# A change to a kernel

A Trainium2 kernel in Tile for eight cores. Each change is traced through the code before it is run; then its result is given, and at the end why.

## The inputs

From the reference program:

~~~python
D_MODEL = 1024
BATCH = 1
SEQ = 512
DEPTH = 2
HEAD_DIM = 64
FOX_HEADS = 8
DIFF_HEADS = 4
DIFF_VDIM = 2 * HEAD_DIM
Q_BLOCK = 128
ROPE_THETA = 10000.0
FOX_W = FOX_HEADS * HEAD_DIM
DIFF_QK_W = DIFF_HEADS * 2 * HEAD_DIM
DIFF_V_W = DIFF_HEADS * DIFF_VDIM
ATTN_IN_W = 3 * FOX_W + FOX_HEADS + 2 * DIFF_QK_W + DIFF_V_W
ATTN_CAT_W = FOX_W + DIFF_V_W
SSM_D_INNER = 2 * D_MODEL
SSM_HEAD_DIM = 64
SSM_HEADS = SSM_D_INNER // SSM_HEAD_DIM
SSM_GROUPS = 8
SSM_STATE = 128
SSM_CONV = 4
SSM_CHUNK = 128
SSM_CONV_DIM = SSM_D_INNER + 2 * SSM_GROUPS * SSM_STATE
SSM_IN_W = SSM_D_INNER + SSM_CONV_DIM + SSM_HEADS
D_FF = ((-(-8 * D_MODEL // 3)) + 255) // 256 * 256
NORM_EPS = 1e-6
GATED_NORM_EPS = 1e-5
N_ATTN_LAYERS = (DEPTH + 1) // 2
N_SSM_LAYERS = DEPTH // 2
kernel_name = "fox_diff_mamba2_hybrid_trunk"
_drawn_inputs = setup_float32
def setup_float32(seed: int = 0) -> dict:
    key = jax.random.key(0)
    k = jax.random.split(key, 20)
    nrm = jax.random.normal
    f32 = jnp.float32
    NA, NM = N_ATTN_LAYERS, N_SSM_LAYERS
    dt0 = jnp.exp(jax.random.uniform(k[11], (NM, SSM_HEADS), f32, math.log(1e-3), math.log(1e-1)))
    return {
        "x": nrm(k[0], (BATCH, SEQ, D_MODEL), f32),
        "norm_mix": 1.0 + 0.02 * nrm(k[1], (DEPTH, D_MODEL), f32),
        "norm_ffn": 1.0 + 0.02 * nrm(k[2], (DEPTH, D_MODEL), f32),
        "attn_w_in": nrm(k[3], (NA, D_MODEL, ATTN_IN_W), f32) * D_MODEL ** -0.5,
        "attn_b_forget": jax.random.uniform(k[4], (NA, FOX_HEADS), f32, 1.0, 4.0),
        "attn_w_out": nrm(k[5], (NA, ATTN_CAT_W, D_MODEL), f32) * ATTN_CAT_W ** -0.5,
        "diff_lambda": 0.1 * nrm(k[6], (NA, 4, HEAD_DIM), f32),
        "diff_subln": 1.0 + 0.02 * nrm(k[7], (NA, DIFF_VDIM), f32),
        "ssm_w_in": nrm(k[8], (NM, D_MODEL, SSM_IN_W), f32) * D_MODEL ** -0.5,
        "ssm_conv_w": nrm(k[9], (NM, SSM_CONV, SSM_CONV_DIM), f32) * SSM_CONV ** -0.5,
        "ssm_conv_b": 0.02 * nrm(k[10], (NM, SSM_CONV_DIM), f32),
        "ssm_dt_bias": dt0 + jnp.log(-jnp.expm1(-dt0)),
        "ssm_a_log": jnp.log(jax.random.uniform(k[12], (NM, SSM_HEADS), f32, 1.0, 16.0)),
        "ssm_d": 1.0 + 0.02 * nrm(k[13], (NM, SSM_HEADS), f32),
        "ssm_norm": 1.0 + 0.02 * nrm(k[14], (NM, SSM_D_INNER), f32),
        "ssm_w_out": nrm(k[15], (NM, SSM_D_INNER, D_MODEL), f32) * SSM_D_INNER ** -0.5,
        "ffn_w_gate": nrm(k[16], (DEPTH, D_MODEL, D_FF), f32) * D_MODEL ** -0.5,
        "ffn_w_up": nrm(k[17], (DEPTH, D_MODEL, D_FF), f32) * D_MODEL ** -0.5,
        "ffn_w_down": nrm(k[18], (DEPTH, D_FF, D_MODEL), f32) * D_FF ** -0.5,
        "final_norm": 1.0 + 0.02 * nrm(k[19], (D_MODEL,), f32),
    }
def setup_float32(seed=0):
    import zlib
    import numpy as np
    out = dict(_drawn_inputs(seed))
    spreads = {}
    factors = {'norm_ffn': 2.866,
     'diff_subln': 3.948,
     'ssm_conv_b': 3.219,
     'ssm_d': 6.618,
     'ssm_norm': 4.337,
     'final_norm': 2.839}
    for name, (base, spread) in spreads.items():
        noise = np.random.default_rng([zlib.crc32(name.encode()), seed]).standard_normal(out[name].shape)
        drawn = base * np.exp(spread * noise) if base else spread * noise
        out[name] = __import__('jax').numpy.asarray(drawn.astype(out[name].dtype))
    for name, factor in factors.items():
        out[name] = (out[name] * factor).astype(out[name].dtype)
    return out
def setup_inputs():
    return {k: jnp.asarray(v).astype(jnp.bfloat16) for k, v in setup_float32(0).items()}
~~~

## The kernel

This version passes the check below. Parts that the changes do not touch are left out, as marked.

~~~python
import math
import einops
import ml_dtypes
import numpy as np
import concourse.bass as bass
from concourse import mybir
BF = mybir.dt.bfloat16
F32 = mybir.dt.float32
FR = mybir.dt.float32r
AF = mybir.ActivationFunctionType
OP = mybir.AluOpType
AX = mybir.AxisListType.X
NEG = -1e30
DBG = {}
PRM = {}
class _View:
    def __init__(self, buf, steps, arr):
        self.buf, self.steps, self.arr = buf, steps, arr
    def _n(self, step, arr):
        return _View(self.buf, self.steps + [step], arr)
    def __getitem__(self, idx):
        i2 = idx if isinstance(idx, tuple) else (idx,)
        dummy = tuple(
            i if isinstance(i, (int, slice)) else slice(0, self.arr.shape[n]) for n, i in enumerate(i2)
        )
        arr = self.arr[dummy]
        for n, i in enumerate(i2):
            if not isinstance(i, (int, slice)):
                arr = _Box(self.arr, n, i, dummy).shrink()
        return self._n(lambda a: a[idx], arr)
    def rearrange(self, pat, **kw):
        return self._n(lambda a: a.rearrange(pat, **kw), einops.rearrange(self.arr, pat, **kw))
    def to_broadcast(self, shape):
        return self._n(lambda a: a.to_broadcast(shape), np.broadcast_to(self.arr, shape))
    def bitcast(self, dt):
        return self._n(lambda a: a.bitcast(dt), self.arr)
    def unsqueeze(self, d):
        return self._n(lambda a: a.unsqueeze(d), np.expand_dims(self.arr, d))
    @property
    def shape(self):
        return self.arr.shape
    def real(self):
        a = self.buf.tile()
        for s in self.steps:
            a = s(a)
        return a
    def box(self):
        lo, hi = int(self.arr.min()), int(self.arr.max())
        w = self.buf.width
        bits = np.zeros(w, np.uint8)
        bits[(self.arr[0] % w).ravel()] = 1
        return lo // w, hi // w, int.from_bytes(np.packbits(bits).tobytes(), "big")
class _Box:
    def __init__(self, arr, n, i, dummy):
        self.arr, self.n, self.i, self.dummy = arr, n, i, dummy
    def shrink(self):
        size = self.i.size if hasattr(self.i, "size") else 128
        d = list(self.dummy)
        d[self.n] = slice(0, size)
        return self.arr[tuple(d)]
class _Buf:
    def __init__(self, shape, dt, make, tag=None, ready=0.0, over=(), dyn=False):
        self.shape, self.dt, self.make, self.tag = list(shape), dt, make, tag
        self.width = int(np.prod(shape[1:]))
        self.arr = np.arange(int(np.prod(shape)), dtype=np.int32).reshape(shape)
        self._tile = None
        self.acc = []
        self.over = over
        self.psum = False
        self.users = []
        self.freed = None
    def tile(self):
        if self._tile is None:
            self._tile = self.make()
        return self._tile
    def __getitem__(self, idx):
        return _View(self, [], self.arr)[idx]
class _Op:
    __slots__ = ("eng", "calls", "dur", "lat", "deps", "succ", "prio", "start", "end", "idx", "bufs", "table", "bytes", "bonus", "inst", "fill", "cols")
class _Rec:
    def __init__(self):
        self.ops = []
        self.last_pe = None
        self.bonus = 0.0
        self.chain = []
        self.depth = 2
        self.join = False
    def add(self, eng, call, reads, writes, dur, lat, table=None, merge=None, nbytes=0):
        op = merge
        if op is None:
            op = _Op()
            op.eng, op.calls, op.dur, op.lat, op.deps, op.succ = eng, [], 0.0, lat, {}, []
            op.cols = 0
            op.idx, op.bufs, op.table, op.bytes, op.bonus, op.inst = len(self.ops), [], table, 0, self.bonus, None
            self.ops.append(op)
        op.calls.append(call)
        op.dur += dur
        op.bytes += nbytes
        for v, wr in [(r, False) for r in reads] + [(w, True) for w in writes]:
            b = v.buf
            box = v.box()
            if not b.acc:
                for o in b.over:
                    for a, _, _ in o.acc:
                        if a is not op:
                            op.deps[a.idx] = a
            for a, aw, ab in b.acc:
                if (wr or aw) and a is not op:
                    if box[0] <= ab[1] and ab[0] <= box[1] and box[2] & ab[2]:
                        op.deps[a.idx] = a
            b.acc.append((op, wr, box))
            if b not in op.bufs:
                op.bufs.append(b)
                b.users.append(op)
        return op
    def schedule(self, caps):
        ops = self.ops
        for op in ops:
            for a in op.deps.values():
                a.succ.append(op)
        for op in reversed(ops):
            op.prio = op.dur + op.lat + max((s.prio for s in op.succ), default=0.0)
        left = {op.idx: len(op.deps) for op in ops}
        avail = {}
        for op in ops:
            avail.setdefault(op.eng, [])
        for op in ops:
            if left[op.idx] == 0:
                avail[op.eng].append(op)
        free = dict.fromkeys(avail, 0.0)
        free["PE"] = 0.6
        slots = {t: [0.0] * n for t, n in caps.items()}
        holders = {}
        remaining = {}
        dma_free = 0.0
        table = None
        cols = {}
        sp_ends = []
        FILL, FILL_MIN = PRM.get("fill", 0.75), PRM.get("fmin", 0.2)
        def clock(t):
            k = int((t + 8.5) / 3.4133)
            if cols.get(k - 1, 0.0) < 3450:
                return 1.2
            return 2.4 if cols.get(k - 2, 0.0) < 3450 else 1.95
        order = []
        done = 0
        while done < len(ops):
            best = None
            for e, lst in avail.items():
                cand = []
                for op in lst:
                    t = free[e]
                    for a in op.deps.values():
                        t = max(t, a.end)
                    ok = True
                    need = {}
                    for b in op.bufs:
                        if b.tag is not None and b not in holders:
                            need[b.tag] = need.get(b.tag, 0) + 1
                    for tg, n in need.items():
                        fr = sorted(slots[tg])
# ... lines 162 to 170 left out
                if e in ("SP",):
                    t, op = min(cand, key=lambda c: c[1].idx)
                else:
                    t, op = max((c for c in cand if c[0] <= t0 + PRM.get("tol", 0.12)), key=lambda c: c[1].prio + c[1].bonus)
                if best is None or t < best[0]:
                    best = (t, e, op)
            assert best is not None, "no op can run: " + str({t: len(s) for t, s in slots.items()})
            t, e, op = best
            if e == "SP":
                if len(sp_ends) >= 8:
                    t = max(t, sp_ends[-8])
            avail[e].remove(op)
            op.start = t
            dur = op.dur
            if e == "ACT" and op.table is not None:
                if table not in op.table:
                    dur += 1.3
                    table = op.table[0]
            if e == "PE":
                gap = t - free["PE"] - 0.1
                nf = 0
                if gap > FILL_MIN:
                    nf = max(0, int(gap * (0.9 if t < 4.0 else FILL) / (256e-3 / clock(t - gap))))
                op.fill = nf
                tk = int((t - gap * 0.5 + 8.5) / 3.4133)
                cols[tk] = cols.get(tk, 0.0) + 256.0 * nf
                left_us, cur = op.dur * 1.95, t
                while left_us > 1e-9:
                    tk = int((cur + 8.5) / 3.4133)
                    room = (tk + 1) * 3.4133 - 8.5 - cur + 1e-6
                    done_us = min(left_us, room * clock(cur))
                    cols[tk] = cols.get(tk, 0.0) + done_us / (op.dur * 1.95) * op.cols
                    cur += done_us / clock(cur)
                    left_us -= done_us
                dur = cur - t
            free[e] = t + dur
            if op.bytes:
                s = max(t + (1.25 if e == "SP" else 0.25), dma_free)
                dma_free = s + op.bytes / 358e3
                op.end = dma_free + op.lat
                if e == "SP":
                    sp_ends.append(op.end)
            else:
                op.end = t + dur + op.lat
            for b in op.bufs:
                if b.tag is not None:
# ... lines 217 to 223 left out
                    if remaining[b] == 0:
                        slots[b.tag].append(max(u.end for u in b.users))
            order.append(op)
            done += 1
            for s in op.succ:
                left[s.idx] -= 1
                if left[s.idx] == 0:
                    avail[s.eng].append(s)
        order.sort(key=lambda o: o.start)
        self.est = max(o.end for o in ops)
        return order
def _real(x):
    return x.real() if isinstance(x, _View) else x
class _Eng:
    def __init__(self, rec, name, eng):
        self.rec, self.name, self.eng = rec, name, eng
    def __getattr__(self, meth):
        def f(*args, **kw):
            vs = [a for a in args if isinstance(a, _View)] + [a for a in kw.values() if isinstance(a, _View)]
            if "out" in kw:
                outs = [kw["out"]] if isinstance(kw["out"], _View) else []
            else:
                outs = [args[0]] if isinstance(args[0], _View) else []
            if kw.get("accum_out") is not None:
                outs.append(kw["accum_out"])
            ids = {id(o) for o in outs}
            reads = [v for v in vs if id(v) not in ids]
            fn = getattr(self.eng, meth)
            gate = None
            if self.name == "SP" and self.rec.chain:
                gate = self.rec.chain[max(0, len(self.rec.chain) - self.rec.depth)]
            def call():
                i = fn(*[_real(a) for a in args], **{k: _real(v) for k, v in kw.items()})
                op.inst = i
                if gate is not None:
                    self.rec.tc.add_manual_dep(
                        i.ins, gate.inst.ins.name,
                        mybir.DependencyInfo(mybir.DependencyClass.Sync, mybir.DependencyReason.DATA),
                        reason="load order",
                    )
            dur, lat, table, merge, nb = self.cost(meth, args, kw, outs, reads)
            op = self.rec.add(self.name, call, reads, outs, dur, lat, table, merge, nb)
            if gate is not None:
                op.deps[gate.idx] = gate
                if nb > 100000:
                    self.rec.chain.append(op)
            if self.name == "PE":
                op.cols += int(np.prod(outs[0].shape[1:]))
                self.rec.last_pe = (op, outs[0])
            return op
        return f
    def cost(self, meth, args, kw, outs, reads):
        o = outs[0] if outs else reads[0]
        n = int(np.prod(o.shape[1:])) if len(o.shape) > 1 else 1
        psum = any(v.buf.psum for v in outs + reads)
        f32 = any(v.buf.dt == F32 for v in outs + reads)
        if self.name == "PE":
            dur = max(n / 1.95, 30.0) / 1e3
            if meth in ("matmul", "transpose") and reads[0].buf.dt == F32:
                dur *= 4
            if meth == "matmul" and reads[0].buf.dt == FR:
                dur *= 2
            merge = None
            if (kw.get("start") is False or self.rec.join) and self.rec.last_pe is not None and not getattr(self.rec, "brk", False):
                lo, lv = self.rec.last_pe
                if lv.buf is o.buf and lo.idx == len(self.rec.ops) - 1:
                    merge = lo
            self.rec.brk = False
            return dur, 0.22, None, merge, 0
        if self.name == "DVE":
            k = 1 / 0.96
            if meth in ("tensor_tensor",) and not f32 and not psum:
                k /= 2
            elif meth in ("tensor_copy", "tensor_scalar", "memset") and not f32 and not psum:
                k /= 4
            if meth in ("reduce_sum",):
                n = int(np.prod(reads[0].shape[1:]))
            base = 0.13 if meth in ("tensor_scalar", "scalar_tensor_tensor") and n > 64 else 0.07
            if meth == "tensor_scalar" and psum:
                return 0.07 + n * 0.78e-3, 0.13, None, None, 0
            return base + n * k / 1e3, 0.13, None, None, 0
        if self.name == "ACT":
            fn = kw.get("func")
            table = None
            if fn == AF.Exp:
                table = (0, 6)
            elif fn == AF.Tanh:
                table = (0,)
            elif fn == AF.Ln:
                table = (6,)
            if fn == AF.Ln:
                return 1.4, 0.13, None, None, 0
            if fn == AF.Exp and outs[0].buf.nm == "scrap":
                return 1.4, 0.13, None, self.rec.ops[-1], 0
            dur = 0.06 + n / 1200 + (0.0 if any(v.buf.psum for v in reads) else 0.03)
            if kw.get("accum_out") is not None:
                dur += 0.15
            return dur, 0.145, table, None, 0
        if self.name == "POOL":
            if kw.get("op") == OP.pow:
                return 0.36 + 0.15 * n, 0.12, None, None, 0
            if meth == "memset":
                return 0.04 + n / 1280, 0.12, None, None, 0
            return 0.1 + n / 450, 0.12, None, None, 0
        if self.name == "SP":
            rows = 128 if not outs else o.shape[0]
            nb = n * rows * (4 if o.buf.dt == F32 else 2)
            run = o.shape[-1] * (4 if o.buf.dt == F32 else 2)
            if run < 512:
                nb = max(2 * nb, n * rows // o.shape[-1] * 158)
# ... lines 334 to 373 left out
def kernel(tc, ins, outs):
    nc = tc.nc
    rec = _Rec()
    rec.tc = tc
    V, S, G = _Eng(rec, "DVE", nc.vector), _Eng(rec, "ACT", nc.scalar), _Eng(rec, "POOL", nc.gpsimd)
    T, D = _Eng(rec, "PE", nc.tensor), _Eng(rec, "SP", nc.sync)
# ... lines 380 to 389 left out
    ) as sb_, tc.sbuf_pool(name="ep", bufs=1) as ep, tc.psum_pool(name="ps", bufs=1) as pp_:
        class Pool:
            def __init__(self, pool, rot, psum=False):
                self.pool, self.rot, self.psum = pool, rot, psum
            def tile(self, shape, dt, name, tag=None, bufs=None):
                tag = tag or name
                if self.rot:
                    bufs = bufs or 2
                    caps[tag] = max(caps.get(tag, 0), bufs)
                    b = _Buf(
                        shape, dt, lambda: self.pool.tile(list(shape), dt, name=name, tag=tag, bufs=caps[tag]), tag=tag
                    )
                else:
                    b = _Buf(shape, dt, lambda: self.pool.tile(list(shape), dt, name=name, tag=name, bufs=1))
                b.psum = self.psum
                b.nm = name
                return b
        wp, gp, sb, pp = Pool(wp_, False), Pool(gp_, False), Pool(sb_, True), Pool(pp_, True, True)
        eoff = {}
        ebufs = []
        def place(key, shape, dt, name, over):
            n = 1
            for d in shape[1:]:
                n *= d
            n = -(-n * (2 if dt == BF else 4) // 32) * 32
            o = eoff.get(key, 0)
            eoff[key] = o + n
            b = _Buf(shape, dt, lambda: ep.tile(list(shape), dt, name=name, offset=o), over=over)
            b.nm = name
            return b
        def early(shape, dt, name):
            b = place("e", shape, dt, name, ())
            ebufs.append(b)
            return b
        def late(shape, dt, name):
            return place("l", shape, dt, name, ebufs)
        def pmm(shape=(128, 512), dt=F32):
            return pp.tile(list(shape), dt, tag="mm", name="mm", bufs=3)
        def paux(shape=(128, 512), dt=F32):
            return pp.tile(list(shape), dt, tag="aux", name="aux", bufs=4)
        halfs = wp.tile([128, 256], BF, name="halfs")
        V.memset(halfs[:], 0.5)
        consts = wp.tile([128, 6, 128], BF, name="consts")
        ident, upper, negtri, perm, ones, negup = (consts[:, i, :] for i in range(6))
        identf = wp.tile([128, 128], FR, name="identf")
        ident32 = wp.tile([128, 128], F32, name="ident32")
        v1a = wp.tile([8, 128], BF, name="v1a")
        v1 = wp.tile([16, 128], BF, name="v1")
# ... lines 438 to 454 left out
        dmask = wp.tile([128, 512], BF, name="dmask")
# ... lines 456 to 458 left out
        bf_c = wp.tile([128, 1], BF, name="bf_c")
# ... lines 460 to 462 left out
        lamb = wp.tile([128, 256], BF, name="lamb")
# ... lines 464 to 467 left out
        v1s = wp.tile([1, 128], BF, name="v1s")
# ... lines 469 to 471 left out
        g_row = wp.tile([128, 128], BF, name="g_row")
# ... lines 473 to 483 left out
        w_ao_f = wp.tile([128, 4, 128], BF, name="w_ao_f")
        w_ao_d = wp.tile([128, 4, 128], BF, name="w_ao_d")
# ... lines 486 to 490 left out
        def tload(out, in_):
            tiny.append((out, in_))
        def some(n):
            for _ in range(min(n, len(tiny))):
                o, i = tiny.pop(0)
                D.dma_start(out=o, in_=i)
        v2 = wp.tile([24, 128], BF, name="v2")
# ... lines 498 to 509 left out
        sv = wp.tile([128, 3, 4], BF, name="sv")
# ... lines 511 to 515 left out
        def load_ffn(i):
            al = late if i else (lambda sh, dt, name: wp.tile(sh, dt, name=name))
# ... lines 518 to 524 left out
            def load_d(gate=None):
                if gate is not None:
                    rec.chain = [gate]
                wd = ins["ffn_w_down"][i].rearrange("(r q) f -> r q f", r=8)
                for a, n in ((0, 8), (8, 8), (16, 6)):
                    D.dma_start(
                        out=d[:, a:a + n, :].rearrange("q a f -> q (a f)"),
                        in_=wd[:, 16 * a:16 * (a + n), :].rearrange("r (p a) f -> r p (a f)", p=16),
                    )
# ... lines 534 to 538 left out
        w_s = wp.tile([128, 8, 772], BF, name="w_s")
        wsi = ins["ssm_w_in"][0].rearrange("(k p) f -> p k f", p=128)
        L8 = {}
        def ssm_loads(gate):
            rec.chain = [gate]
            D.dma_start(out=w_s[:, :, 0:256], in_=wsi[:, :, bass.ds(pid * 256 + 2048, 256)])
            D.dma_start(out=w_s[:, :, 256:384], in_=wsi[:, :, bass.ds(pid * 128 + 4096, 128)])
            D.dma_start(out=w_s[:, :, 384:512], in_=wsi[:, :, bass.ds(pid * 128 + 5120, 128)])
            D.dma_start(out=w_s[:, :, 512:768], in_=wsi[:, :, bass.ds(pid * 256, 256)])
            D.dma_start(out=w_s[:, :, 768:772], in_=wsi[:, :, bass.ds(pid * 4 + 6144, 4)])
        def late_loads():
            L8["ut"] = late([128, 4, 515], BF, name="ut")
            G.memset(L8["ut"][:, :, 0:3], 0.0)
            L8["w_so"] = late([128, 16, 128], BF, name="w_so")
        def out_loads(gate):
            rec.chain = [gate]
            D.dma_start(out=L8["w_so"][:], in_=ins["ssm_w_out"][0].rearrange("(k p) f -> p k f", p=128))
            load_ffn(1)()
        rec.bonus = PRM.get("prep", 12.0)
        V.tensor_copy(identf[:], ident)
        G.tensor_copy(out=ident32[:], in_=ident)
        nhalf = wp.tile([128, 16], F32, name="nhalf")
        scrap = wp.tile([128, 1], F32, name="scrap")
        G.memset(nhalf[:], -0.5)
        vc1 = wp.tile([128, 16], F32, name="vc1")
        t = paux((128, 512), BF)
        T.transpose(t[:, 0:1], v1s[:], ident[0:1, 0:1])
        V.tensor_copy(vc1[:, 0:1], t[:, 0:1])
        ta = paux((128, 512), BF)
        T.transpose(ta[:, 0:8], v1a[:], ident[0:8, 0:8])
        vca = wp.tile([128, 8], F32, name="vca")
        V.tensor_copy(vca[:], ta[:, 0:8])
# ... lines 571 to 573 left out
        subln8 = wp.tile([128, 1], F32, name="subln8")
# ... lines 575 to 577 left out
        lp = wp.tile([128, 2, 64], F32, name="lp")
        lv = lamb[:].rearrange("p (a b c) -> p a b c", a=2, b=2)
        V.tensor_tensor(out=lp[:], in0=lv[:, :, 0, :], in1=lv[:, :, 1, :], op=OP.mult)
        ls = wp.tile([128, 4], F32, name="ls")
        V.reduce_sum(ls[:, 0:2], lp[:], axis=AX)
        S.activation(out=ls[:, 2:4], in_=ls[:, 0:2], func=AF.Exp)
        nlam = wp.tile([128, 1], F32, name="nlam")
        V.tensor_tensor(out=nlam[:], in0=ls[:, 3:4], in1=ls[:, 2:3], op=OP.subtract)
        V.tensor_scalar(out=nlam[:], in0=nlam[:], scalar1=-lam_init, scalar2=None, op0=OP.add)
        bfc = wp.tile([128, 1], F32, name="bfc")
        V.tensor_copy(bfc[:], bf_c[:])
        def late_vectors():
            t = paux((128, 512), BF)
            T.transpose(t[:, 0:5], v1[0:5, :], ident[0:5, 0:5])
            V.tensor_copy(vc1[:, 8:13], t[:, 0:5])
        sel = wp.tile([64, 4], BF, name="sel")
        rowhl = [wp.tile([64, 2, 128], BF, name=f"rowhl{h}") for h in range(2)]
        vc2 = wp.tile([128, 24], F32, name="vc2")
        L8["dg"] = late([128, 20, 128], BF, name="dg")
        svf = wp.tile([128, 3, 4], F32, name="svf")
        nA = wp.tile([128, 4], F32, name="nA")
        dcol = wp.tile([128, 2], F32, name="dcol")
        dgd = late([128, 2, 128], BF, name="dgd")
        def ssm_prep():
            for h in range(2):
                G.memset(rowhl[h][:], 0.0)
            V.tensor_tensor(out=sel[:], in0=ident[0:64, 0:4], in1=ident[0:64, 4:8], op=OP.add)
            V.tensor_tensor(out=sel[:], in0=sel[:], in1=ident[0:64, 32:36], op=OP.add)
            t = paux((128, 512), BF)
            T.transpose(t[:, 0:20], v2[0:20, :], ident[0:20, 0:20])
# ... lines 608 to 613 left out
            V.tensor_copy(svf[:], sv[:])
            S.activation(out=nA[:], in_=svf[:, 1, :], func=AF.Exp)
            V.tensor_scalar(out=nA[:], in0=nA[:], scalar1=-1.0, scalar2=None, op0=OP.mult)
            for j in range(2):
# ... lines 618 to 620 left out
        YD = [gp.tile([128, 8, 128], BF, name=f"yd{h}") for h in range(2)]
        XG = [[gp.tile([128, 8, 256], BF, name=f"xg{s}{h}") for h in range(2)] for s in range(2)]
        XG.append(XG[0])
        ST = [[gp.tile([128, 8, 2], F32, name=f"st{s}{h}") for h in range(2)] for s in range(3)]
        HF = [[gp.tile([128, 8, 256], BF, name=f"hf{h}{m}") for m in range(3)] for h in range(2)]
        YS = [[gp.tile([128, 2, 8, 128], BF, name=f"ys{h}{m}") for m in range(2)] for h in range(2)]
        YF = [YS[h][0][:].rearrange("p q r f -> p (q r f)")[:, 0:1024].rearrange("p (a f) -> p a f", a=4) for h in range(2)]
        XF = [
            [XG[1][h][:].rearrange("p a b -> p (a b)").rearrange("p (j r f) -> p j r f", j=2, r=8)[:, j] for j in range(2)]
            for h in range(2)
        ]
        ST3 = [[gp.tile([128, 8, 1], F32, name=f"sf{h}{j}") for j in range(2)] for h in range(2)]
        shared = [*YD, *sum(XG[:2], []), *sum(ST, []), *sum(ST3, []), *sum(HF, []), *sum(YS, [])]
        xres = wp.tile([128, 512], F32, name="xres")
        nsem = 2 * (2 + 3 + 3 + 6 + 2 + 4)
        live = {}
        SPREAD = "R (p a) f -> S (R p) a f"
        def gather(dst, src, pat="R p f -> S p R f"):
            def call():
                cc = live["cc"]
                sem = live["sems"].pop(0)
                d, s_ = dst.real(), src.real()
                sizes = {"p": 16} if "(R p)" in pat else None
                inc = cc.remote_dma_broadcast_einops(d, s_, remote_sem=sem, repeat=pat, sizes=sizes)
                cc.wait_inc(sem, inc, acquire=[d])
            n = int(np.prod(dst.shape)) * (4 if dst.buf.dt == F32 else 2)
            rec.add("POOL", call, [src], [dst], 0.06, 0.6, nbytes=n)
        def bcast_row(rt, want05):
            p = paux((128, 256))
# ... lines 650 to 654 left out
            rb = sb.tile([128, 256], F32, name="rb")
            S.activation(out=rb[:], in_=p[:], func=AF.Copy)
            rb05 = None
            if want05:
                rb05 = sb.tile([128, 256], F32, name="rb05")
                S.activation(out=rb05[:], in_=p[:], func=AF.Copy, scale=0.5)
            return rb, rb05
        def pow_rstd(dst, src, n, scale, eps):
            w = src.shape[-1]
            ms = sb.tile([128, 4], F32, name="ms")
            V.tensor_scalar(out=ms[:, 0:n], in0=src, scalar1=scale, scalar2=eps, op0=OP.mult, op1=OP.add)
            G.tensor_tensor(out=dst, in0=ms[:, 0:n], in1=nhalf[:, 0:n], op=OP.pow)
        def norm_in(st, want05=True):
            tot = sb.tile([128, 2], F32, name="tot")
            V.reduce_sum(tot[:], st[:].rearrange("p r j -> p j r"), axis=AX)
            rt = sb.tile([128, 2], FR, name="rt")
            G.tensor_tensor(out=rt[:], in0=tot[:], in1=nhalf[:, 0:2], op=OP.pow)
            rb, rb05 = bcast_row(rt, want05)
            return rt, rb, rb05
        def pre_x(h, g):
            xrg = sb.tile([128, 256], F32, name="xrg")
            S.activation(out=xrg[:], in_=xres[:, h * 256:(h + 1) * 256], func=AF.Copy, scale=g)
            return xrg
        def send_x(s, h, g, xrg, upd):
            xr = xres[:, h * 256:(h + 1) * 256]
            xs = sb.tile([128, 256], BF, name="xs")
            V.scalar_tensor_tensor(out=xs[:], in0=upd, scalar=g, in1=xrg[:], op0=OP.mult, op1=OP.add)
            gather(XG[s][h][:], xs[:])
            V.tensor_tensor(out=xr, in0=upd, in1=xr, op=OP.add)
            sq = sb.tile([128, 256], BF, name="sq")
            S.activation(out=sq[:], in_=xr, func=AF.Square)
            p = paux((128, 2))
            for j in range(2):
                T.matmul(p[:, j:j + 1], sq[:, j * 128:(j + 1) * 128], ones[:, 0:1], start=True, stop=True)
            st = sb.tile([128, 2], F32, name="stl")
            V.tensor_scalar(
                out=st[:], in0=p[:], scalar1=1.0 / 1024, scalar2=1e-6 / 8, op0=OP.mult, op1=OP.add
            )
            gather(ST[s][h][:], st[:])
        def ln1p(e):
            S.activation(out=e[:], in_=e[:], func=AF.Ln, bias=1.0)
            S.activation(out=scrap[:], in_=nhalf[:, 0:1], func=AF.Exp)
        xg0 = early([128, 8, 512], BF, name="xg0")
        ss = wp.tile([128, 4], F32, name="ss")
        rt0 = wp.tile([128, 4], FR, name="rt0")
        junk = early([128, 1024], BF, name="junk")
        def xin_half(h):
            for j in range(2):
                b = 2 * h + j
                S.activation(out=junk[:], in_=xt[:, b, :], func=AF.Square, accum_out=ss[:, b:b + 1])
            pow_rstd(rt0[:, 2 * h:2 * h + 2], ss[:, 2 * h:2 * h + 2], 2, 1.0 / 1024, 1e-6)
            for kk in range(4):
# ... lines 707 to 711 left out
                for k2 in range(2):
# ... lines 713 to 718 left out
                    else:
                        S.activation(
                            out=xg0[:, k, h * 256:(h + 1) * 256], in_=p[:, k2, :], func=AF.Copy, scale=g0[k]
                        )
        fqT = wp.tile([64, 512], BF, name="fqT")
        fkT = wp.tile([64, 512], BF, name="fkT")
        dkT = wp.tile([128, 512], BF, name="dkT")
        dqT = wp.tile([128, 2, 128], BF, name="dqT")
        vt = wp.tile([128, 4, 192], BF, name="vt")
        lfh = wp.tile([128, 4], BF, name="lfh")
        lfl = wp.tile([128, 4], BF, name="lfl")
        nb = wp.tile([128, 512], F32, name="nb")
        nbm = wp.tile([128, 512], F32, name="nbm")
        ff = wp.tile([128, 4], F32, name="ff")
        def rope(dst, praw, rbs, cos, sin, n):
            raw = sb.tile([128, 256], BF, name="rraw")
            V.tensor_tensor(out=raw[:, 0:n], in0=praw, in1=rbs, op=OP.mult)
            p = paux((128, 256))
            T.matmul(p[:, 0:n], perm, raw[:, 0:n], start=True, stop=True)
            a = sb.tile([128, 256], F32, name="ra", bufs=1)
            b = sb.tile([128, 256], F32, name="rbb", bufs=1)
            G.tensor_tensor(out=a[:, 0:n], in0=raw[:, 0:n], in1=cos, op=OP.mult)
            V.tensor_tensor(out=b[:, 0:n], in0=p[:, 0:n], in1=sin, op=OP.mult)
            V.tensor_tensor(out=dst, in0=a[:, 0:n], in1=b[:, 0:n], op=OP.add)
        def attn_proj(h):
            c0 = h * 256
# ... lines 745 to 747 left out
            for j in range(2):
# ... lines 749 to 753 left out
                    )
                V.tensor_scalar(
                    out=ff[:, b:b + 1], in0=p[:, j:j + 1], scalar1=rt[:, j:j + 1].bitcast(F32), scalar2=bfc[:],
                    op0=OP.mult, op1=OP.add,
                )
            z = ff[:, 2 * h:2 * h + 2]
            e = sb.tile([128, 2], F32, name="lse")
            S.activation(out=e[:], in_=z, func=AF.Abs)
            S.activation(out=e[:], in_=e[:], func=AF.Exp, scale=-1.0)
            ln1p(e)
            lf = sb.tile([128, 2], F32, name="lf")
            V.scalar_tensor_tensor(out=lf[:], in0=z, scalar=0.0, in1=e[:], op0=OP.min, op1=OP.subtract)
            V.tensor_copy(lfh[:, 2 * h:2 * h + 2], lf[:])
            V.tensor_tensor(out=lfl[:, 2 * h:2 * h + 2], in0=lf[:], in1=lfh[:, 2 * h:2 * h + 2], op=OP.subtract)
            p = paux((128, 256))
            mm = []
            for b in range(2 * h, 2 * h + 2):
                for l in (lfh, lfl):
                    lb = l[:, b:b + 1].to_broadcast([128, 128])
# ... lines 773 to 780 left out
            if h:
                S.activation(
                    out=nb[:, c0:c0 + 256], in_=p[:], func=AF.Identity, scale=-8.0, bias=nb[:, c0 - 1:c0]
                )
            else:
                S.activation(out=nb[:, c0:c0 + 256], in_=p[:], func=AF.Copy, scale=-8.0)
            for q in range(2):
                s0 = c0 + q * 128
                V.tensor_tensor(out=nbm[:, s0:s0 + 128], in0=nb[:, s0:s0 + 128], in1=negtri, op=OP.add)
            p = pmm()
            for k in range(8):
# ... lines 792 to 807 left out
        def attn_val(h):
            rt = rt0[:, 2 * h:2 * h + 2]
            for j in range(2):
                b = 2 * h + j
                p = pmm()
                for k in range(8):
                    T.matmul(
                        p[:, 0:192], xg0[:, k, b * 128:(b + 1) * 128], w_at[:, k, 384:576],
                        start=k == 0, stop=k == 7,
                    )
                S.activation(out=vt[:, b, :], in_=p[:, 0:192], func=AF.Copy, scale=rt[:, j:j + 1].bitcast(F32))
        def softmax_part(ps, adds, W, stage):
            sc = sb.tile([128, 512], F32, name="sc", tag="sc", bufs=3)
            nm = sb.tile([128, 2], F32, name="nm", bufs=4)
            if len(adds) == 1:
                a, lo, hi = adds[0]
                V.tensor_tensor_reduce(
                    out=sc[:, lo:hi], in0=ps[:, lo:hi], in1=a, scale=-0.125, scalar=3e38,
                    op0=OP.add, op1=OP.min, accum_out=nm[:, 0:1],
                )
            else:
                for i, (a, lo, hi) in enumerate(adds):
                    V.tensor_tensor_reduce(
                        out=sc[:, lo:hi], in0=ps[:, lo:hi], in1=a, scale=-0.125, scalar=3e38,
                        op0=OP.add, op1=OP.min, accum_out=nm[:, i:i + 1],
                    )
                V.tensor_tensor(out=nm[:, 0:1], in0=nm[:, 0:1], in1=nm[:, 1:2], op=OP.min)
            pr = sb.tile([128, 512], BF, name="pr", bufs=3)
            rs = sb.tile([128, 1], F32, name="rs", bufs=4)
            S.activation(
                out=pr[:, 0:W], in_=sc[:, 0:W], func=AF.Exp, scale=-1.0, bias=nm[:, 0:1], accum_out=rs[:]
            )
            r = sb.tile([128, 1], F32, name="rr", bufs=4)
            V.reciprocal(r[:], rs[:])
            return pr, r
        yd_s = [sb.tile([128, 128], BF, name=f"yds{h}", bufs=1) for h in range(2)]
        yf_s = [sb.tile([64, 256], BF, name=f"yfs{h}", bufs=1) for h in range(2)]
        def attn_core(h):
            W = 256 * (h + 1)
            prs = []
            for c in range(2):
# ... lines 849 to 853 left out
                dgm = sb.tile([128, 128], BF, name="dgm", bufs=4)
# ... lines 855 to 869 left out
            wT = sb.tile([128, 512], BF, name="wT", bufs=3)
# ... lines 871 to 876 left out
            ob = sb.tile([128, 128], BF, name="ob")
            so = sb.tile([128, 2], F32, name="so")
            S.activation(out=ob[:], in_=po[:], func=AF.Square, accum_out=so[:, 0:1])
            ob2 = sb.tile([128, 128], BF, name="ob2")
            V.tensor_copy(ob2[:], po[:])
            pow_rstd(so[:, 1:2], so[:, 0:1], 1, 1.0 / 128, 1e-6)
            dgm = sb.tile([128, 128], BF, name="dgm", bufs=4)
# ... lines 884 to 888 left out
            for j in range(2):
                qb = 2 * h + j
                W = (qb + 1) * 128
# ... lines 892 to 897 left out
                dgm = sb.tile([128, 128], BF, name="dgm", bufs=4)
# ... lines 899 to 905 left out
                wT = sb.tile([128, 512], BF, name="wT", bufs=3)
# ... lines 907 to 914 left out
        def xres_init():
            p = paux((128, 512), BF)
            for b in range(4):
                T.transpose(p[:, b * 128:(b + 1) * 128], xo[:, b, :], ident)
            V.tensor_copy(xres[:], p[:])
# ... lines 920 to 935 left out
        def ffn_up(i, s, h):
# ... lines 937 to 940 left out
            for m, (a, n) in enumerate(((0, 128), (128, 128), (256, 96))):
# ... lines 942 to 948 left out
                gn = sb.tile([128, 256], BF, name="gn")
                V.tensor_tensor(out=gn[0:n, :], in0=pg[0:n, 0:256], in1=rb05[0:n, :], op=OP.mult)
                th = sb.tile([128, 256], BF, name="th")
                S.activation(out=th[0:n, :], in_=gn[0:n, :], func=AF.Tanh)
                sg = sb.tile([128, 256], BF, name="sg")
                V.scalar_tensor_tensor(
                    out=sg[0:n, :], in0=th[0:n, :], scalar=1.0, in1=gn[0:n, :], op0=OP.add, op1=OP.mult
                )
                y = sb.tile([128, 256], BF, name="yy", bufs=4)
                V.tensor_tensor(out=y[0:n, :], in0=pu[0:n, 0:256], in1=sg[0:n, :], op=OP.mult)
                gather(HF[h][m][:, 0:n // 16, :], y[0:n, :], SPREAD)
        def ffn_down(h):
            xrg = pre_x(h, g_mix1)
            p = pmm()
            for m, n in enumerate((8, 8, 6)):
                rec.brk = True
                for a in range(n):
                    T.matmul(
                        p[:, 0:256], w_d[0][:, 8 * m + a, :], HF[h][m][:, a, :],
                        start=m == 0 and a == 0, stop=m == 2 and a == 5,
                    )
            tmp = sb.tile([128, 256], F32, name="dtmp")
            V.tensor_tensor(out=tmp[:], in0=p[:, 0:256], in1=rbs[(0, h)][:], op=OP.mult)
            send_x(1, h, g_mix1, xrg, tmp[:])
        def ffn_down_fin(h):
# ... lines 974 to 977 left out
            xT = sb.tile([128, 2, 128], F32, name="xT")
            S.activation(out=xT[:], in_=pT[:], func=AF.Copy)
            for j in range(2):
                p = pmm()
                for m, n in enumerate((8, 8, 6)):
                    rec.brk = True
                    for a in range(n):
                        T.matmul(
                            p[:, 0:128], HF[h][m][:, a, j * 128:(j + 1) * 128], w_d[1][:, 8 * m + a, :],
                            start=m == 0 and a == 0, stop=m == 2 and a == 5,
                        )
                xn = sb.tile([128, 128], F32, name="xn")
                V.scalar_tensor_tensor(
                    out=xn[:], in0=p[:, 0:128], scalar=rts[(1, h)][:, j:j + 1].bitcast(F32), in1=xT[:, j, :],
                    op0=OP.mult, op1=OP.add,
                )
                sq = sb.tile([128, 128], F32, name="sqf")
                st = sb.tile([128, 2], F32, name="stl")
                V.tensor_tensor_reduce(
                    out=sq[:], in0=xn[:], in1=xn[:], scale=1.0 / 1024, scalar=1e-6 / 8, op0=OP.mult, op1=OP.add,
                    accum_out=st[:, 0:1],
                )
                gather(ST3[h][j][:], st[:, 0:1])
                xs = sb.tile([128, 128], BF, name="xsf")
# ... lines 1002 to 1005 left out
        def ssm_half(h):
# ... lines 1007 to 1018 left out
            if h == 0:
                out_loads(rec.last_pe[0])
            dz = sb.tile([128, 2, 4], F32, name="dz")
            for j in range(2):
                V.scalar_tensor_tensor(
                    out=dz[:, j, :], in0=pd[:, j, :], scalar=rt[:, j:j + 1].bitcast(F32), in1=svf[:, 0, :],
                    op0=OP.mult, op1=OP.add,
                )
            e = sb.tile([128, 2, 4], F32, name="dte")
            S.activation(out=e[:], in_=dz[:], func=AF.Abs)
            S.activation(out=e[:], in_=e[:], func=AF.Exp, scale=-1.0)
            ln1p(e)
            dt = sb.tile([128, 2, 4], F32, name="dt")
            V.scalar_tensor_tensor(out=dt[:], in0=dz[:], scalar=0.0, in1=e[:], op0=OP.max, op1=OP.add)
            adt = sb.tile([128, 2, 4], F32, name="adt")
            V.tensor_tensor(out=adt[:], in0=dt[:], in1=nA[:].unsqueeze(1).to_broadcast([128, 2, 4]), op=OP.mult)
            ahl = sb.tile([128, 2, 2, 4], BF, name="ahl")
            V.tensor_copy(ahl[:, :, 0, :], adt[:])
            V.tensor_tensor(out=ahl[:, :, 1, :], in0=adt[:], in1=ahl[:, :, 0, :], op=OP.subtract)
            pr = paux((8, 2, 128))
            for j in range(2):
# ... lines 1040 to 1051 left out
            nacs = sb.tile([128, 2, 4], F32, name="nacs")
            V.tensor_scalar(out=nacs[:], in0=pc[:], scalar1=-1.0, scalar2=None, op0=OP.mult)
            sil = sb.tile([128, 4, 256], BF, name="sil")
            for q in range(4):
# ... lines 1056 to 1068 left out
                th = sb.tile([128, 256], BF, name="th")
                S.activation(out=th[:], in_=p2[:, 0:256], func=AF.Tanh)
                V.scalar_tensor_tensor(
                    out=sil[:, q, :], in0=th[:], scalar=1.0, in1=p2[:, 0:256], op0=OP.add, op1=OP.mult
                )
            szs = sb.tile([128, 2, 256], BF, name="szs")
            for q in range(2):
# ... lines 1076 to 1080 left out
                zl = sb.tile([128, 256], BF, name="gn")
                V.tensor_tensor(out=zl[:], in0=p[:, 0:256], in1=rb[:], op=OP.mult)
                th = sb.tile([128, 256], BF, name="th")
                S.activation(out=th[:], in_=zl[:], func=AF.Tanh, scale=0.5)
                V.scalar_tensor_tensor(
                    out=szs[:, q, :], in0=th[:], scalar=1.0, in1=zl[:], op0=OP.add, op1=OP.mult
                )
            gt = sb.tile([128, 2, 256], BF, name="gt")
            for j in range(2):
                c = 2 * h + j
                tk = slice(j * 128, (j + 1) * 128)
                BT, CT = sil[:, 2, tk], sil[:, 3, tk]
                pa = paux((128, 4, 128))
                if c:
# ... lines 1095 to 1102 left out
                    E = sb.tile([128, 4, 128], BF, name="E")
                    S.activation(out=E[:], in_=pe[:], func=AF.Exp)
                    eend = sb.tile([128, 4], F32, name="eend")
                    S.activation(out=eend[:], in_=pe[:, :, 127], func=AF.Exp)
                T.matmul(
                    pa[:], ident, negup.unsqueeze(1).to_broadcast([128, 4, 128]), start=True, stop=False
# ... lines 1109 to 1114 left out
                L = sb.tile([128, 4, 128], BF, name="L")
# ... lines 1116 to 1120 left out
                X = sb.tile([128, 4, 64], BF, name="X")
# ... lines 1122 to 1125 left out
                Bt = sb.tile([128, 128], BF, name="Bt")
                S.activation(out=Bt[:], in_=pt[:, 2, :], func=AF.Copy)
                Xd = sb.tile([128, 4, 64], BF, name="Xd")
# ... lines 1129 to 1133 left out
                cbm = sb.tile([128, 128], BF, name="cbm")
                V.tensor_copy(cbm[:], pcb[:])
                Gm = sb.tile([128, 4, 128], BF, name="Gm")
# ... lines 1137 to 1139 left out
                CE = None
                if c:
                    CE = sb.tile([128, 4, 128], BF, name="CE")
# ... lines 1143 to 1146 left out
                for q in range(2):
                    T.matmul(py[:, q, :], dgd[:, q, :], sil[:, q, tk], start=True, stop=False)
                    rec.join = True
                    for hh in range(2):
                        o = py[hh * 64:hh * 64 + 64, q, :]
                        H = 2 * q + hh
# ... lines 1153 to 1170 left out
                sq = sb.tile([128, 2, 128], BF, name="gsq")
# ... lines 1172 to 1175 left out
                rg = sb.tile([128, 1], FR, name="rg")
# ... lines 1177 to 1179 left out
                yo = sb.tile([128, 2, 128], BF, name="yo")
# ... lines 1181 to 1185 left out
        def ssm_out(h):
            xrg = pre_x(h, g_ffn[1])
            p = pmm()
            for j in range(2):
                rec.brk = True
                for r in range(8):
                    for q in range(2):
                        T.matmul(
                            p[:, j * 128:(j + 1) * 128], L8["w_so"][:, 2 * r + q, :], YS[h][j][:, q, r, :],
                            start=r == 0 and q == 0, stop=r == 7 and q == 1,
                        )
            send_x(2, h, g_ffn[1], xrg, p[:, 0:256])
        def fin_out(h):
            for j in range(2):
                tot = sb.tile([128, 1], F32, name="totf")
                V.reduce_sum(tot[:], ST3[h][j][:].rearrange("p r j -> p j r"), axis=AX)
                rt = sb.tile([128, 1], F32, name="rtf")
                G.tensor_tensor(out=rt[:], in0=tot[:], in1=nhalf[:, 0:1], op=OP.pow)
                b = 2 * h + j
                o = YS[h][j][:].rearrange("p q r f -> p (q r f)")[:, 0:1024]
                src = XF[h][j].rearrange("p r f -> p (r f)")
                V.tensor_scalar(out=o, in0=src, scalar1=rt[:], scalar2=None, op0=OP.mult)
                D.dma_start(out=outs[0][0][b * 128:(b + 1) * 128, :], in_=o)
# ... lines 1209 to 1226 left out
        for si, (late_half, fn, arg) in enumerate(stages):
# ... lines 1228 to 1230 left out
        wps = pp.tile([128, 512], F32, tag="warm", name="warm", bufs=1)
        def fill(n):
            for _ in range(n):
                nc.tensor.matmul(
                    wps.tile()[:, 0:256], halfs.tile()[:, 0:128], halfs.tile()[:], start=True, stop=True
                )
# ... lines 1237 to 1243 left out
        E = mybir.EngineType
        real = [t.tile() for t in shared]
# ... lines 1246 to 1252 left out
~~~

## The check

Each version is built for the chip and then run in the instruction-level simulator with its race detector on. The run must end, and the outputs must be finite and agree with the reference within bounds. A version can fail by a data race, a semaphore race, a deadlock, NaN or inf, wrong values, a read of memory that it has not written, or a refusal by the build. The simulator fills memory that was never written with NaN and refuses most reads of bytes that still belong to an earlier tile. Tile gives a tile its slot at its first write; tiles of one tag take their slots in the order in which the code first writes them, while other ready work may be reordered; a deadlock over slots is found when the kernel is built. The race detector takes semaphore waits and drains, with what follows from them, as order. Queue order serves between TensorE's matmuls and transposes, except in the row-tile case below; on another engine it does not order a compute instruction's write after an earlier compute instruction's read, whatever the distance. It also counts as data races, when nothing orders them, two engines on one PSUM bank and 32-partition quadrant, reads included; two matmuls from different row tiles of one tiling mode into one bank and quadrant; and two Pool instructions in which different Q7 cores both read or both write the same 16 partitions, the cores being counted from each operand's start partition. A wait on an engine's compute instruction covers its earlier compute instructions. Most reads of SBUF or PSUM bytes last written under another tensor's name are refused, padding included.

## Change 1, to the kernel above

~~~diff
--- before.py
+++ after.py
@@ -76,7 +76,7 @@
     def __getitem__(self, idx):
         return _View(self, [], self.arr)[idx]
 class _Op:
-    __slots__ = ("eng", "calls", "dur", "lat", "deps", "succ", "prio", "start", "end", "idx", "bufs", "table", "bytes", "bonus", "inst", "fill", "cols")
+    __slots__ = ("eng", "calls", "dur", "lat", "deps", "succ", "prio", "start", "end", "idx", "bufs", "table", "bytes", "bonus", "inst", "fill", "cols", "pre")
 class _Rec:
     def __init__(self):
         self.ops = []
@@ -90,7 +90,7 @@
         if op is None:
             op = _Op()
             op.eng, op.calls, op.dur, op.lat, op.deps, op.succ = eng, [], 0.0, lat, {}, []
-            op.cols = 0
+            op.cols, op.pre = 0, 0.0
             op.idx, op.bufs, op.table, op.bytes, op.bonus, op.inst = len(self.ops), [], table, 0, self.bonus, None
             self.ops.append(op)
         op.calls.append(call)
@@ -133,7 +133,7 @@
         holders = {}
         remaining = {}
         dma_free = 0.0
-        table = None
+        table = 6
         cols = {}
         sp_ends = []
         FILL, FILL_MIN = PRM.get("fill", 0.75), PRM.get("fmin", 0.2)
@@ -149,7 +149,7 @@
             for e, lst in avail.items():
                 cand = []
                 for op in lst:
-                    t = free[e]
+                    t = free[e] + op.pre
                     for a in op.deps.values():
                         t = max(t, a.end)
                     ok = True
@@ -181,6 +181,7 @@
                     t = max(t, sp_ends[-8])
             avail[e].remove(op)
             op.start = t
+            t -= op.pre
             dur = op.dur
             if e == "ACT" and op.table is not None:
                 if table not in op.table:
@@ -311,10 +312,6 @@
                 table = (0,)
             elif fn == AF.Ln:
                 table = (6,)
-            if fn == AF.Ln:
-                return 1.4, 0.13, None, None, 0
-            if fn == AF.Exp and outs[0].buf.nm == "scrap":
-                return 1.4, 0.13, None, self.rec.ops[-1], 0
             dur = 0.06 + n / 1200 + (0.0 if any(v.buf.psum for v in reads) else 0.03)
             if kw.get("accum_out") is not None:
                 dur += 0.15
@@ -558,7 +555,6 @@
         V.tensor_copy(identf[:], ident)
         G.tensor_copy(out=ident32[:], in_=ident)
         nhalf = wp.tile([128, 16], F32, name="nhalf")
-        scrap = wp.tile([128, 1], F32, name="scrap")
         G.memset(nhalf[:], -0.5)
         vc1 = wp.tile([128, 16], F32, name="vc1")
         t = paux((128, 512), BF)
@@ -634,6 +630,9 @@
         xres = wp.tile([128, 512], F32, name="xres")
         nsem = 2 * (2 + 3 + 3 + 6 + 2 + 4)
         live = {}
+        rec.add(
+            "ACT", lambda: nc.scalar.preload_act_table_set("natural_log_exp_and_others"), [], [], 1.28, 0.0
+        ).bonus = 1e3
         SPREAD = "R (p a) f -> S (R p) a f"
         def gather(dst, src, pat="R p f -> S p R f"):
             def call():
@@ -691,9 +690,16 @@
                 out=st[:], in0=p[:], scalar1=1.0 / 1024, scalar2=1e-6 / 8, op0=OP.mult, op1=OP.add
             )
             gather(ST[s][h][:], st[:])
-        def ln1p(e):
-            S.activation(out=e[:], in_=e[:], func=AF.Ln, bias=1.0)
-            S.activation(out=scrap[:], in_=nhalf[:, 0:1], func=AF.Exp)
+        def ln1p_exp_abs(e, z):
+            def call():
+                er, zr = e.real(), z.real()
+                nc.scalar.preload_act_table_set("natural_log_exp_and_others")
+                nc.scalar.activation(out=er, in_=zr, func=AF.Abs)
+                nc.scalar.activation(out=er, in_=er, func=AF.Exp, scale=-1.0)
+                nc.scalar.activation(out=er, in_=er, func=AF.Ln, bias=1.0)
+                nc.scalar.preload_act_table_set("exp_and_others")
+            op = rec.add("ACT", call, [z], [e], 1.28 + 0.6 + 1.28, 0.145 - 1.28, (0,))
+            op.pre = 1.28
         xg0 = early([128, 8, 512], BF, name="xg0")
         ss = wp.tile([128, 4], F32, name="ss")
         rt0 = wp.tile([128, 4], FR, name="rt0")
@@ -760,7 +766,7 @@
             e = sb.tile([128, 2], F32, name="lse")
             S.activation(out=e[:], in_=z, func=AF.Abs)
             S.activation(out=e[:], in_=e[:], func=AF.Exp, scale=-1.0)
-            ln1p(e)
+            S.activation(out=e[:], in_=e[:], func=AF.Ln, bias=1.0)
             lf = sb.tile([128, 2], F32, name="lf")
             V.scalar_tensor_tensor(out=lf[:], in0=z, scalar=0.0, in1=e[:], op0=OP.min, op1=OP.subtract)
             V.tensor_copy(lfh[:, 2 * h:2 * h + 2], lf[:])
@@ -1025,9 +1031,7 @@
                     op0=OP.mult, op1=OP.add,
                 )
             e = sb.tile([128, 2, 4], F32, name="dte")
-            S.activation(out=e[:], in_=dz[:], func=AF.Abs)
-            S.activation(out=e[:], in_=e[:], func=AF.Exp, scale=-1.0)
-            ln1p(e)
+            ln1p_exp_abs(e[:], dz[:])
             dt = sb.tile([128, 2, 4], F32, name="dt")
             V.scalar_tensor_tensor(out=dt[:], in0=dz[:], scalar=0.0, in1=e[:], op0=OP.max, op1=OP.add)
             adt = sb.tile([128, 2, 4], F32, name="adt")
~~~

### Trace

1. Hunks in order.
- `_Op.__slots__` gains `"pre"`; `add` sets `op.cols, op.pre = 0, 0.0`. Python bookkeeping only.
- `schedule`: `table = 6` in place of `None`; `t = free[e] + op.pre`; after `op.start = t` comes `t -= op.pre`. This touches the emission order.
- `cost`: the two special returns for `Ln` and for `scrap` go.
- `scrap` goes: 4 bytes per partition in pool `wp`.
- A new ACT op with no operands preloads `natural_log_exp_and_others`, bonus 1e3.
- `ln1p` becomes `ln1p_exp_abs`: one recorded op holding a preload, Abs, Exp, Ln and another preload. It reads `dz` and writes `dte`.
- `attn_proj`: `ln1p(e)` becomes a plain `Ln` on `lse`.
- `ssm_half`: Abs, Exp and `ln1p` become the one call on `dte`.
No PSUM tag, matmul, semaphore count or shape changes.

2. Is `pre` defined for every op? `_Op()` is constructed only in the `op is None` branch of `add`, where `op.cols, op.pre = 0, 0.0` now stands. A merged op keeps its own value. `.bonus = 1e3` is set on the return of `rec.add`, which ends in `return op`, and `bonus` is already a slot. Closed.

3. Can the composite op be emitted before its producer or after a consumer? Its candidate time is `t = free[e] + 1.28`, raised to each dependency's `a.end`. Take ACT free at 100.00 and `dz` ready at 100.50: t = 101.28. If `dz` is ready at 105.00, t = 105.00. `op.start = t` is stored before the subtraction, so the sort key is never below the producer's end.
For the end, take start 105.00. After the subtraction t = 103.72, dur = 3.16, `free` = 106.88, and lat = 0.145 - 1.28 = -1.135, so `op.end` = 105.745. With table 6 active the 1.3 penalty makes it 107.045. Both exceed the start, so a consumer's sort key follows. The negative latency never gives an end before the start. The next ACT op starts at 106.88 or later, and the preceding one freed ACT by 103.72. The sort is stable. Closed by the positive difference 0.745.

4. Does the operand-free preload survive `add` and `schedule`? The access loop over reads and writes has no trips, so `op.bufs` is empty and `op.deps` is `{}`. `left[op.idx]` is 0, so it goes into `avail["ACT"]` at the start. `need` stays empty, and the loop over `op.bufs` at completion does nothing. Its `op.table` is None, so the penalty test is skipped. `op.bytes` is 0, so the end is t + 1.28. The bonus makes it the choice among ACT candidates within the tolerance. Parts of `schedule` are left out, among them the lines forming `t0`; nothing is guessed about them.

5. Does the appended op break a PE merge? A merge requires `lo.idx == len(self.rec.ops) - 1`. The preload is recorded beside `live = {}`, between definitions, with no accumulation chain visibly open there. The composite in `ssm_half` lies after the scalar_tensor_tensor ops on `dz`, and those already broke any chain. The following group begins on `pr = paux((8, 2, 128))`. Closed.

6. Does removing the `scrap` merge leave something depending on `self.rec.ops[-1]`? The sole printed user was the deleted return, and its only feeder was the second line of `ln1p`, deleted as well. Both printed calls of `ln1p` are replaced. No printed line names `scrap` any more. Its only input, `nhalf`, still has its memset and its other readers. No wait loses its producer. Closed.

7. Are the values the same? The old `ssm_half` sequence was e = |dz|, e = exp(-e), e = ln(e + 1). The composite does `AF.Abs` from `zr` into `er`, then `AF.Exp` with `scale=-1.0`, then `AF.Ln` with `bias=1.0`. The consumer is still `max(dz,0) + e`, which is softplus. In `attn_proj` the same `Ln` with bias 1.0 stays, and `min(z,0) - e` follows. exp(-|z|) is at most 1, so Ln sees 1 to 2 and no NaN can arise there. Closed.

8. Are the raw instructions inside `call` ordered? They bypass `_Eng`, but they are issued on `nc.scalar` with real tile operands, and Tile tracks accesses per instruction. Abs to Exp to Ln through `er` are read-after-write on one engine, for which Tile produces the waits. `e.real()` obtains the `dte` tile, and its first write is the Abs, before Exp reads. `dz` was written for j = 0 and j = 1, all eight columns per partition, and `dz[:]` as a read overlaps both writers, so both are in `op.deps`. Closed.

9. Could an activation run with the wrong table? The Trainium skill's ScalarE page warns that a function missing from the active set returns wrong values without a fault, and that a compiler pass normally places a load before each activation that needs one. The explicit preloads add loads. By code: the first set contains both exp and ln, so `attn_proj` and the softmax Exp are served. Abs is filler in both of these sets. In the composite, Ln directly follows its own set's load. The closing preload restores `exp_and_others`, which has exp and tanh for the later `AF.Tanh`. The first FFN Tanh, after the attention, has no explicit load; that rests on the compiler's insertion, which also covers any reordering of a preload by Tile. No fault follows from the printed lines.

10. Is the new instruction legal? `preload_act_table_set` has no memory operand, so alignment, PSUM and dtype rules do not apply. Both names, `natural_log_exp_and_others` and `exp_and_others`, are shipped set names. The Trainium skill does not say how this builder method is defined; nothing shown refuses it.

11. Could the altered order create a slot deadlock or an overlay read? Changed costs move ACT ops and hence the first writes of rotating tags such as `sc`, `pr`, `mm` and `aux`. The schedule models slots: a tile takes one from `slots[b.tag]`, and one returns only when all users are placed. The emitted order follows that simulation, and a failure would trip `no op can run`. The early and late overlays keep their `over` dependencies. No cycle is forced by a printed line, but the order of the whole run cannot be formed by hand. Space shrinks by the `scrap` tile. PSUM tiles are unchanged, and Tile orders cross-engine bank use.

12. Weighing: no certain fault was found. The riskiest new access is the composite's in-place chain on `dte`; it is closed by the `[z], [e]` declaration and by Tile's own tracking of `er`. The residual risks are a slot cycle from the altered order and an unexpected treatment of the preload. The forecast is a pass.

Verdict before the run: it passes the check (chance of passing: 83 in 100).

### Result

The version passed the check.

## Why change 1 passed

A near version read memory that it had not written, or went out of bounds:

~~~text
concourse.bass_interp.WorkerFailure: Worker process crashed during simulation: 3 (exit code 1), 4 (exit code 1), 5 (exit code 1), 6 (exit code 1), 8 (exit code 1)
Worker 3 raised RuntimeError: Attempt to read data for sbuf tensor dz_1483 (id: 274) accessed memory that's uninitialized
(The other workers' errors are in this exception's `raised`, and on stderr.)
~~~

From that version to this one:

~~~diff
--- before.py
+++ after.py
@@ -181,6 +181,6 @@
                     t = max(t, sp_ends[-8])
             avail[e].remove(op)
+            op.start = t
             t -= op.pre
-            op.start = t
             dur = op.dur
             if e == "ACT" and op.table is not None:
~~~

The place most likely to break is the composite op's read of `dz`. It runs an ACT preload before its input is needed, so the scheduler charges `op.pre = 1.28` ahead of the data. The printed code decides the case: `schedule` runs `order.sort(key=lambda o: o.start)` and returns `order`, so `start` fixes the order of the ops. Here `t = free[e] + op.pre` is raised to every `a.end`, and `op.start = t` is stored before `t -= op.pre`. The key is then never below the end of either `dz` write.

The near version swaps those two lines. With `dz` ready at 105.00 and ACT waiting for it, the key becomes 103.72. A `dz` write costs 0.07 + 4/960 plus 0.13 latency, about 0.204, so the last one starts near 104.80 and sorts after the composite. The first `dz` write likely does too. The Abs then reads `dz` before its last write, and likely before any. That fits "sbuf tensor dz_1483 ... uninitialized" (the message names the tensor and not the instruction, but only this op has a nonzero `pre`, so every other reader of `dz` still sorts after its writes). The declared `[z]` did not help there: it sets the modelled time, while the emission follows `start`.

The trace in hindsight. The forecast was right. Step 3 decided it: it followed `op.start = t` before the subtraction, and its 101.28, 106.88, 105.745, 107.045 and 0.745 all recount. Step 12 names the wrong spot as riskiest, "the composite's in-place chain on `dte`"; it is the `dz` read of step 3, and the near version keeps the same `[z], [e]` declaration and still fails. Step 9 slips where it says that Ln directly follows its own set's load: Abs and Exp, which that set also holds, run in between, so its conclusion stands. Step 9 rests on the compiler inserting a table load for the Tanh, step 10 on an unprinted builder method, and steps 4 and 11 partly on left-out lines of `schedule`. The pass settles, for the simulator, the doubts of steps 10 and 11: no refusal and no slot deadlock. It says nothing about table loads on a chip.

To carry over. Where a home-made scheduler sorts ops by a stored start time and a change lets an op begin setup before its inputs are ready, check that the stored key is the time after the inputs, not the setup's start; a declared dependency does not protect a read that is emitted ahead of its writer.
